# A change to a kernel

A Trainium2 kernel in Tile. Each change is traced through the code before it is run; then its result is given, and at the end why.

## The inputs

From the reference program:

~~~python
D_MODEL = 1024
BATCH = 1
SEQ = 2048
DEPTH = 1
PLE_DIM = 256
MIX_WIDTH = D_MODEL
GDN_WIDTH = MIX_WIDTH // 2
HGRN_WIDTH = MIX_WIDTH - GDN_WIDTH
HEAD_DIM = 128
GDN_HEADS = GDN_WIDTH // HEAD_DIM
HGRN_HEADS = HGRN_WIDTH // HEAD_DIM
CONV_WIDTH = 4
GDN_CHUNK = 64
HGRN_CHUNK = 16
D_FF = 4 * D_MODEL
EPS = 1e-6
OFF_GDN_QKV = 0
OFF_GDN_Z = OFF_GDN_QKV + 3 * GDN_WIDTH
OFF_GDN_A = OFF_GDN_Z + GDN_WIDTH
OFF_GDN_B = OFF_GDN_A + GDN_HEADS
OFF_HG_F = OFF_GDN_B + GDN_HEADS
OFF_HG_I = OFF_HG_F + HGRN_WIDTH
OFF_HG_Q = OFF_HG_I + HGRN_WIDTH
OFF_HG_G = OFF_HG_Q + HGRN_WIDTH
IN_COLS = OFF_HG_G + HGRN_WIDTH
kernel_name = 'hymba_gdn_hgrn2_sandwich_ple'
_drawn_inputs = setup_inputs
def setup_inputs(seed: int = 0) -> dict:
    key = jax.random.key(seed)
    ks = jax.random.split(key, 20)
    f32 = jnp.float32
    nrm = lambda k, shape, scale: scale * jax.random.normal(k, shape, f32)
    gain = lambda k, shape: 1.0 + 0.02 * jax.random.normal(k, shape, f32)
    return {
        'x': jax.random.normal(ks[0], (BATCH, SEQ, D_MODEL), f32),
        'p': jax.random.normal(ks[1], (DEPTH, BATCH, SEQ, PLE_DIM), f32),
        'pre_mix_norm': gain(ks[2], (DEPTH, D_MODEL)),
        'w_in': nrm(ks[3], (DEPTH, D_MODEL, IN_COLS), D_MODEL ** -0.5),
        'gdn_conv': nrm(ks[4], (DEPTH, CONV_WIDTH, 3 * GDN_WIDTH), CONV_WIDTH ** -0.5),
        'gdn_a_log': jnp.log(jax.random.uniform(ks[5], (DEPTH, GDN_HEADS), f32, 1.0, 16.0)),
        'gdn_dt_bias': nrm(ks[6], (DEPTH, GDN_HEADS), 0.1),
        'gdn_norm': gain(ks[7], (DEPTH, HEAD_DIM)),
        'hgrn_lb_logits': nrm(ks[8], (DEPTH, HGRN_WIDTH), 1.0),
        'hgrn_norm': gain(ks[9], (DEPTH, HEAD_DIM)),
        'w_out': nrm(ks[10], (DEPTH, MIX_WIDTH, D_MODEL), MIX_WIDTH ** -0.5),
        'post_mix_norm': gain(ks[11], (DEPTH, D_MODEL)),
        'pre_mlp_norm': gain(ks[12], (DEPTH, D_MODEL)),
        'w_mlp_up': nrm(ks[13], (DEPTH, D_MODEL, D_FF), D_MODEL ** -0.5),
        'w_mlp_down': nrm(ks[14], (DEPTH, D_FF, D_MODEL), D_FF ** -0.5),
        'post_mlp_norm': gain(ks[15], (DEPTH, D_MODEL)),
        'w_ple_proj': nrm(ks[16], (DEPTH, PLE_DIM, D_MODEL), PLE_DIM ** -0.5),
        'ple_norm': gain(ks[17], (DEPTH, D_MODEL)),
        'w_ple_gate': nrm(ks[18], (DEPTH, D_MODEL, D_MODEL), D_MODEL ** -0.5),
    }
def setup_inputs(seed=0):
    import zlib
    import numpy as np
    out = dict(_drawn_inputs(seed))
    spreads = {}
    factors = {'gdn_a_log': 4.188,
     'gdn_dt_bias': 8.0,
     'gdn_norm': 21.2,
     'hgrn_norm': 15.867,
     'post_mix_norm': 10.544,
     'pre_mlp_norm': 14.339,
     'post_mlp_norm': 18.501,
     'ple_norm': 36.394}
    for name, (base, spread) in spreads.items():
        noise = np.random.default_rng([zlib.crc32(name.encode()), seed]).standard_normal(out[name].shape)
        drawn = base * np.exp(spread * noise) if base else spread * noise
        out[name] = __import__('jax').numpy.asarray(drawn.astype(out[name].dtype))
    for name, factor in factors.items():
        out[name] = (out[name] * factor).astype(out[name].dtype)
    return out
~~~

## The kernel

This version passes the check below. Parts that the changes do not touch are left out, as marked.

~~~python
from contextlib import ExitStack
from functools import partial
import numpy as np
import concourse.bass as bass
import concourse.tile as tile
from concourse import mybir
from concourse._compat import with_exitstack
F32 = mybir.dt.float32
F32R = mybir.dt.float32r
BF16 = mybir.dt.bfloat16
U32 = mybir.dt.uint32
AF = mybir.ActivationFunctionType
ALU = mybir.AluOpType
AX = mybir.AxisListType
PSUM = bass.MemoryType.PSUM
DRAM = bass.MemoryType.DRAM
P = 128
T = 2048
D = 1024
KD = D // P
QT = 512
NQ = T // QT
NC = QT // P
FF = 4096
PLE = 256
EPS = 1e-6
LEVELS = (1, 2, 4, 8, 16, 32, 64)
SB = 32
NB = P // SB
GR = P // (NC * NB)
GC = SB // GR
R_PREMIX, R_POSTMIX, R_PREMLP, R_POSTMLP, R_PLE = 0, 8, 16, 24, 32
R_GNORM, R_HNORM, R_LB, R_CONV = 40, 41, 42, 46
N_ROWS = R_CONV + 48
C_IDENT, C_NEG, C_UNIT, C_MASK = 0, 1, 3, 4
N_CONST = C_MASK + len(LEVELS)
OUT_STEPS = (1, 5) + tuple(range(7, 15)) + (15, 25)
MLP_STEPS = (1, 5) + tuple(range(7, 25, 2))
A_STEPS = ((3, 6, 7, 8, 9, 10, 12, 14) + tuple(range(16, 24)) + (24, 26, 28, 30, 32, 34, 36)
           + tuple(o for c in range(38, 50, 3) for o in (c, c + 1.5, c + 2))
           + (50, 52, 54, 56, 57, 58, 60, 61))
I_STEPS = (22,)
B_STEPS = (24, 26, 28, 30, 32, 34, 36, 38, 40, 42, 43, 44, 45, 46, 48, 50, 52, 53, 54, 56, 57)
A_AHEAD = (-8, -6)
A_LAST = (A_STEPS[:16] + (24, 25, 27, 28, 29, 30, 31) + tuple(range(32, 44))
          + (44, 46, 48, 49, 50, 51, 53, 54))
B_LAST = tuple(range(24, 38)) + (39, 41, 42, 43, 44, 46, 47)
LAST = 44
# ... lines 49 to 64 left out
def trunk(ctx, tc, x, xT, pT, vecs, w_in, w_ab, gdn_a_log, gdn_dt_bias, w_out, w_up, w_down,
          w_ple, w_gate, consts, out):
    nc = tc.nc
    V, S, G, PE = nc.vector, nc.scalar, nc.gpsimd, nc.tensor
    c0 = ctx.enter_context(tc.tile_pool(name="c0", bufs=1))
    ra = ctx.enter_context(tc.tile_pool(name="ra", bufs=10))
    wctx = ctx.enter_context(ExitStack())
    wp = wctx.enter_context(tc.tile_pool(name="wp", bufs=3, side="right"))
    st = ctx.enter_context(tc.tile_pool(name="st", bufs=2))
    cp = ctx.enter_context(tc.tile_pool(name="cp", bufs=1))
    ones = cp.tile([P, P], F32R, name="ones")
    sm = ctx.enter_context(tc.tile_pool(name="sm", bufs=3))
    sm.tile([P, 16], F32, tag="pad", name="pad", bufs=1)
    dr = ctx.enter_context(tc.tile_pool(name="dr", bufs=1, space=DRAM))
    pm = ctx.enter_context(tc.tile_pool(name="pm", bufs=2, space=PSUM))
    pp = ctx.enter_context(tc.tile_pool(name="pp", bufs=4, space=PSUM))
    ph = pp
    po = ctx.enter_context(tc.tile_pool(name="po", bufs=2, space=PSUM))
    def bank(name, pool=None):
        return (pool or pm).tile([P, QT], F32, tag="ps", name=name)
    def blk(c):
        return slice(c * P, (c + 1) * P)
    mixers = ctx.enter_context(ExitStack())
    cm = mixers.enter_context(tc.tile_pool(name="cm", bufs=1))
    cst = cm.tile([P, N_CONST, P], F32, name="cst")
    rows = cp.tile([N_ROWS, P], F32, name="rows")
    dec = c0.tile([4, 2], F32, name="dec")
# ... lines 92 to 95 left out
    cols = cp.tile([P, N_ROWS], F32, name="cols")
    ple_w = c0.tile([P, KD], F32, name="ple_w")
    def col(r):
        return cols[:, r : r + 1]
    lg = cols[:, R_LB : R_LB + 4]
    lb = c0.tile([P, 4], F32, name="lb")
    lb1 = c0.tile([P, 4], F32, name="lb1")
    ha = c0.tile([P, 4], F32, name="ha")
    hna = c0.tile([P, 4], F32, name="hna")
    hb = c0.tile([P, 4], F32, name="hb")
    nexpa = c0.tile([4, 1], F32, name="nexpa")
# ... lines 107 to 121 left out
    mhalf = c0.tile([P, NC], F32, name="mhalf")
    V.memset(mhalf, -0.5)
    one = cm.tile([P, P], F32, name="one")
    V.memset(one, 1.0)
    V.tensor_copy(ones, one)
    def rsqrt(v):
        G.tensor_tensor(v, v, mhalf, ALU.pow)
    def split(t, eng, raw):
        S.activation(t[:, 0], raw, AF.Copy)
        eng.tensor_tensor(t[:, 1], raw, t[:, 0], ALU.subtract)
    def weights(name, src, k=KD):
        w = wp.tile([P, 2, k, P], F32R, tag="whl", name=f"w_{name}")
        raw = wp.tile([P, k, P], F32, tag="raw", name=f"raw_{name}", bufs=2)
        nc.sync.dma_start(raw, src)
        split(w, G, raw)
        return w
    cached, sumd = {}, {}
    def keep(key, w):
        c = dr.tile([P, 2 * KD * P], F32, name=f"cache_{key}")
        nc.sync.dma_start(c, w.bitcast(F32).rearrange("p h k n -> p (h k n)"))
        cached[key] = c
    def reload(key, name):
        w = wp.tile([P, 2, KD, P], F32R, tag="whl", name=f"w_{name}")
        nc.sync.dma_start(w.bitcast(F32).rearrange("p h k n -> p (h k n)"), cached[key])
        return w
    def gemm(ps, terms):
        n = len(terms)
        for i, (a, b) in enumerate(terms):
            PE.matmul(ps, a, b, start=i == 0, stop=i == n - 1)
    def project(ps, w, xt):
        terms = []
        for k, xk in enumerate(xt):
            terms += [(w[:, 0, k, :], xk[:, 0, :]), (w[:, 0, k, :], xk[:, 1, :]), (w[:, 1, k, :], xk[:, 0, :])]
        gemm(ps, terms)
    def operand(pool, src, name, scale=None, rsb=None, raw=None, stage=None):
        if raw is None:
            raw = stage.tile([P, QT], F32, tag="ld", name=f"raw_{name}", bufs=2)
            nc.sync.dma_start(raw, src)
        if scale is not None:
            V.scalar_tensor_tensor(raw, raw, scale, rsb, ALU.mult, ALU.mult)
        t = pool.tile([P, 2, QT], F32R, tag="ring", name=name)
        split(t, V, raw)
        return t
    def plain(t):
        return t[:, 1].bitcast(F32)
    def split_in_place(t):
        S.activation(t[:, 0], plain(t), AF.Copy)
        V.tensor_tensor(t[:, 1], plain(t), t[:, 0], ALU.subtract)
    def squares(acc, src, k, name, eng=V):
        if acc is None:
            acc = st.tile([P, QT], F32, tag="acc", name=f"acc_{name}", bufs=3)
            S.activation(acc, src, AF.Square)
        else:
            sq = st.tile([P, QT], F32, tag="sq", name=f"sq_{name}_{k}", bufs=1)
            S.activation(sq, src, AF.Square)
            eng.tensor_tensor(acc, acc, sq, ALU.add)
        return acc
    def spread(m, name):
        rd = dr.tile([1, QT], F32, name=f"rd_{name}")
        nc.sync.dma_start(rd.rearrange("o (p n) -> (o p) n", n=NC), m)
        return rd
    def spread_load(rd, name, pool=None, tag="rsb", bufs=2):
        rsb = (pool or st).tile([P, QT], F32, tag=tag, name=f"rsb_{name}", bufs=bufs)
        nc.sync.dma_start(rsb, rd.broadcast_to([P, QT]))
        return rsb
    def row_norm(acc, scale, eps, name):
        out = []
        for _ in norm_steps(acc, scale, eps, name, out.append):
            pass
        return out[0]
    def tok(q):
        return slice(q * QT, (q + 1) * QT)
    mixd = [[dr.tile([P, QT], F32, name=f"mixd{q}_{k}") for k in range(KD)] for q in range(NQ)]
    h1d = [[dr.tile([P, QT], F32, name=f"h1d{q}_{k}") for k in range(KD)] for q in range(NQ)]
    h2d = [[dr.tile([P, QT], F32, name=f"h2d{q}_{k}") for k in range(KD)] for q in range(NQ)]
    ed = [[dr.tile([P, QT], F32, name=f"ed{q}_{k}") for k in range(KD)] for q in range(NQ)]
    ple_r = [None] * NQ
    def norm_steps(acc, scale, eps, name, done, pool=None):
        hl = st.tile([P, 2, QT], F32R, tag="hl", name=f"hl_{name}", bufs=1)
# ... lines 201 to 207 left out
        sd = dr.tile([1, QT], F32, name=f"sd_{name}")
        nc.sync.dma_start(sd, row)
        yield
        m = sm.tile([P, NC], F32, tag="m", name=f"m_{name}")
# ... lines 212 to 216 left out
        rd = dr.tile([1, QT], F32, name=f"rd_{name}")
        nc.sync.dma_start(rd.rearrange("o (p n) -> (o p) n", n=NC), m)
        done(rd)
    def stage_ple(i, name):
        raw = wp.tile([P, KD, P], F32, tag="raw", name=f"raw_{name}", bufs=2)
        nc.sync.dma_start(raw.rearrange("p (d k) n -> p d k n", k=2),
                          w_ple[4 * i : 4 * i + 4].rearrange("d p k n -> p d k n"))
        def ready(eng):
            w = wp.tile([P, 2, KD, P], F32R, tag="whl", name=f"w_{name}")
            for half in range(2):
                sl = slice(half * KD // 2, (half + 1) * KD // 2)
                split(w[:, :, sl], eng, raw[:, sl])
            return w
        return ready
    def embed_tile(q, d, w, pt, accs, pool, bufs):
        ps = bank(f"mme_{q}_{d}")
        project(ps, w[:, :, 2 * (d % 4) : 2 * (d % 4) + 2], pt)
        e = pool.tile([P, QT], F32, tag="ld", name=f"e{q}_{d}", bufs=bufs)
        S.activation(e, ps, AF.Copy)
        accs[q] = squares(accs[q], ps, d, f"e{q}")
        return lambda: nc.sync.dma_start(ed[q][d], e)
    ctx.enter_context(tc.manual_schedule(engines={mybir.EngineType.PE}))
    x_r, xts, accs = {}, {0: []}, {0: None, 1: None}
    turn, second = [0], []
    def next_pool():
        turn[0] += 1
        return ra if (turn[0] - 1) % 28 < 10 else second[0]
    xin = {}
    def mix_operands(q):
        xin[q] = []
        for k in range(KD):
            t = next_pool().tile([P, 2, QT], F32R, tag="ring", name=f"mixT{q}_{k}")
            nc.sync.dma_start(plain(t), mixd[q][k])
            split_in_place(t)
            xin[q].append(t)
            yield
    order = [(q, d) for q in range(NQ) for d in range(KD)]
    staged_out, ready, rests, RAW, RESTS = {}, {}, {}, 3, 5
    def stage_out(j):
        if j < len(order) and (order[j][0] < RAW or order[j][1] < RESTS):
            raw = wp.tile([P, KD, P], F32, tag="raw", name=f"raw_out{j}", bufs=2)
            nc.sync.dma_start(raw, w_out[order[j][1]])
            staged_out[j] = raw
    def ready_out(j):
        if j >= len(order):
            return
        q, d = order[j]
        if j not in staged_out:
            ready[j] = reload(f"out{d}", f"out{j}")
            return
        w = ready[j] = wp.tile([P, 2, KD, P], F32R, tag="whl", name=f"w_out{j}")
        raw = staged_out.pop(j)
        if q < RAW:
            split(w, V, raw)
        else:
            nc.sync.dma_start(w[:, 1].bitcast(F32), rests[d])
            S.activation(w[:, 0], raw, AF.Copy)
        if q == 0 and d < RESTS:
            rests[d] = dr.tile([P, KD, P], F32, name=f"rest{d}")
            nc.sync.dma_start(rests[d], w[:, 1].bitcast(F32))
        elif q == 0:
            keep(f"out{d}", w)
    clock, agenda = [0], {}
    def tick():
        for gen in agenda.pop(clock[0], ()):
            next(gen, None)
        clock[0] += 1
    def half():
        for gen in agenda.pop(clock[0] - 0.5, ()):
            next(gen, None)
    with ExitStack() as ectx:
        es = ectx.enter_context(tc.tile_pool(name="es", bufs=1))
        with tc.manual_schedule(engines={mybir.EngineType.SP}):
            ple0 = stage_ple(0, "plea0")
            praw = [es.tile([P, 2, QT], F32, name=f"praw{q}") for q in range(2)]
            nc.sync.dma_start(praw[0], pT[:, tok(0)].rearrange("(k p) t -> p k t", p=P))
            rows4 = x[tok(0), :].rearrange("(p c) d -> p c d", c=NC)
            xs = es.tile([P, NC, D], F32, name="xs")
# ... lines 295 to 302 left out
            xraw = es.tile([P, KD, QT], F32, name="xraw")
# ... lines 304 to 309 left out
            ss = c0.tile([P, NC], F32, tag="ss", name="ss_x0", bufs=2)
# ... lines 311 to 331 left out
    with mixers as mctx:
        mp = mctx.enter_context(tc.tile_pool(name="mp", bufs=1))
        m2 = mctx.enter_context(tc.tile_pool(name="m2", bufs=2))
        def flat(t):
            return t.rearrange("p a b -> p (a b)")
        def mt(name, tag, bufs=1, shape=(P, NC, P)):
            return mp.tile(list(shape), F32, tag=tag, name=name, bufs=bufs)
        hist = mp.tile([P, 12, 3], F32, name="hist")
        bound = mp.tile([P, 12, 3], F32, name="bound")
        V.memset(bound, 0.0)
        um = {lev: mp.tile([P, NC // 2, P], F32, name=f"um{lev}") for lev in (5, 6)}
        part = {lev: mp.tile([P, NC // 2, P], F32, name=f"part{lev}") for lev in (5, 6)}
        xt_full = mp.tile([P, NC, P], F32, name="xt_full")
# ... lines 345 to 347 left out
        for h in range(8):
            s0 = mp.tile([P, P], F32, tag=f"S{h}", name=f"S{h}_0", bufs=2)
            V.memset(s0, 0.0)
            state[h] = s0
        def x_scale(q):
            ss2 = sm.tile([P, 2, NC], F32, tag="ss2", name=f"ss2_x{q}")
            rows4 = x[tok(q), :].rearrange("(p c) d -> p c d", c=NC)
            halves, loaded = [(c, a) for c in range(NC) for a in range(2)], []
            for i in range(len(halves) + 1):
                if i < len(halves):
                    c, a = halves[i]
                    t = m2.tile([P, QT], F32, tag="ld", name=f"xs{q}_{c}_{a}", bufs=2)
# ... lines 360 to 366 left out
            ss = c0.tile([P, NC], F32, tag="ss", name=f"ss_x{q}", bufs=2)
# ... lines 368 to 372 left out
        def stage(name, src, k=KD):
            raw = wp.tile([P, k, P], F32, tag="raw", name=f"raw_{name}", bufs=2)
            nc.sync.dma_start(raw, src)
            def ready():
                w = wp.tile([P, 2, k, P], F32R, tag="whl", name=f"w_{name}")
                split(w, V, raw)
                return w
            return ready
        def decays(ps, q):
            gb = mt(f"gb_{q}", "gb", 1, (36, QT))
            sp = m2.tile([4, QT], F32, tag="tmp", name=f"sp_{q}")
            se = m2.tile([4, QT], F32, tag="th", name=f"se_{q}")
# ... lines 385 to 395 left out
            gd = dr.tile([4, QT], F32, name=f"gd{q}")
# ... lines 397 to 406 left out
            gcol = sm.tile([P, NC, 36], F32, tag="gcol", name=f"gcol_{q}", bufs=2)
# ... lines 408 to 410 left out
        def boundary():
            w = cols[:, R_CONV : R_CONV + 36].rearrange("p (t j) -> p t j", t=3)
            V.tensor_tensor(bound, hist, w[:, 0, :, None].broadcast_to([P, 12, 3]), ALU.mult)
            for tap, n in ((1, 2), (2, 1)):
                t = sm.tile([P, 12, n], F32, tag="bt", name=f"bt{tap}", bufs=1)
                V.tensor_tensor(t, hist[:, :, tap:], w[:, tap, :, None].broadcast_to([P, 12, n]), ALU.mult)
                V.tensor_tensor(bound[:, :, :n], bound[:, :, :n], t, ALU.add)
        def conv_silu(ps, j, name, tag, bufs, back):
            acc = m2.tile([P, QT], F32, tag="tmp", name=f"acc_{name}")
# ... lines 420 to 425 left out
            y = m2.tile([P, QT], F32, tag=tag, name=f"y_{name}", bufs=bufs)
            def last():
                if back:
                    S.activation(even(y), even(acc), AF.Silu)
                    S.activation(odd(y), odd_back(acc), AF.Silu)
                else:
                    S.activation(y, acc, AF.Silu)
            call(clock[0] + 1, last)
            return y
        def by_pair(t):
            return t.rearrange("p (n two) i -> p n two i", two=2)
        def odd_back(t):
            return t.rearrange("p (n two b i) -> p n two b i", two=2, b=NB, i=SB)[:, :, 1, ::-1]
        def odd(t):
            return t.rearrange("p (n two b i) -> p n two b i", two=2, b=NB, i=SB)[:, :, 1]
        def even(t):
            return t.rearrange("p (n two i) -> p n two i", two=2, i=P)[:, :, 0]
        def turned(src, name, pool=None):
            ps = bank(f"t_{name}", pool)
            for c in range(NC):
                PE.transpose(ps[:, blk(c)], src[:, blk(c)], ident)
            return ps
        def gate(ps, name):
            zt = m2.tile([P, QT], F32, tag="zt", name=f"zt_{name}", bufs=4)
            S.activation(zt, ps, AF.Silu)
            return zt
        def finish(q, h, pso, zt, extra, eps, n):
            og = st.tile([P, QT], F32, tag="late", name=f"og_{n}")
            sq = st.tile([P, QT], F32, tag="acc", name=f"osq_{n}", bufs=3)
# ... lines 455 to 467 left out
        def rows_of(g):
            return slice(g * SB, (g + 1) * SB)
        def gdn_mixer(q, h, live):
# ... lines 471 to 477 left out
            cd = sm.tile([P, NC], F32, tag="cd", name=f"cd_{n}")
            tail = sm.tile([P, NC], F32, tag="tail", name=f"tail_{n}")
# ... lines 480 to 490 left out
            ssk = sm.tile([P, NC], F32, tag="ssk", name=f"ssk_{n}")
            rk = sm.tile([P, NC], F32, tag="rk", name=f"rk_{n}")
            cc = sm.tile([P, NC], F32, tag="cc", name=f"cc_{n}")
            ncc = sm.tile([P, NC], F32, tag="ncc", name=f"ncc_{n}")
            inv = sm.tile([P, NC], F32, tag="inv", name=f"inv_{n}")
            psk = turned(kT, f"k{n}", pp)
            ktail = mt(f"kt_{n}", "ktail", 2)
            for c in range(NC):
                junk = m2.tile([P, P], BF16, tag="jk", name=f"jk_{n}_{c}")
# ... lines 500 to 513 left out
            q2 = m2.tile([P, QT], F32, tag="q2", name=f"q2_{n}")
# ... lines 515 to 537 left out
            ud = dr.tile([NC, NB, SB, SB], F32, name=f"ud_{n}")
# ... lines 539 to 567 left out
            xd = dr.tile([NC, NB, SB, SB], F32, name=f"xd_{n}")
# ... lines 569 to 578 left out
            def pairs(out, lhsT, rhs):
                for p in range(2):
                    PE.matmul(out[:, p], lhsT[:, p], rhs[:, p], start=True, stop=True)
            def two(t):
                return t.rearrange("p (n two) i -> p n (two i)", two=2)
            def pair_bank(name):
                return bank(f"{name}_{n}", pp)[:, : QT // 2].rearrange("p (a i) -> p a i", a=2)
# ... lines 586 to 614 left out
            for c in range(NC):
# ... lines 616 to 618 left out
                r = m2.tile([P, P], F32, tag="r", name=f"r_{n}_{c}", bufs=1)
# ... lines 620 to 623 left out
                w = m2.tile([P, P], F32, tag="w", name=f"w_{n}_{c}")
# ... lines 625 to 628 left out
                s2 = mp.tile([P, P], F32, tag=f"S{h}", name=f"S_{n}_{c}", bufs=2)
# ... lines 630 to 634 left out
            yield from finish(q, h, pso, live.pop("z"), q2, EPS * EPS * P, n)
        def side(t, n, s, late):
            h = n // 2
            return bass.AP(t.tensor, t.offset + (s if late else 0),
                           [list(t.ap[0]), [h - s if late else h + s, 2], [2 * s, h // (2 * s)], [1, s]])
        def side_of_chunks(t, s, late):
            return bass.AP(t.tensor, t.offset + (s if late else 0),
                           [list(t.ap[0]), [QT // 2 - s if late else QT // 2 + s, 2], [P, 2], [2 * s, P // (2 * s)], [1, s]])
        def fold(dst, src, func, scale=1.0):
            for odd in range(2):
                t = src.rearrange("p (n two t) -> p n two t", two=2, t=P)[:, :, odd]
                S.activation(dst[:, odd * QT // 2 : (odd + 1) * QT // 2].rearrange("p (n t) -> p n t", t=P),
                             t[:, :, ::-1] if odd else t, func, scale=scale)
        def hgrn_mixer(q, h, live):
# ... lines 649 to 657 left out
            def by_half(t, s):
                return t.rearrange("p (a n s) -> p a n s", a=2, s=s)
# ... lines 660 to 668 left out
            for lev, s in enumerate(LEVELS):
# ... lines 670 to 695 left out
                if 2 * s < P:
                    keys = m2.tile([P, QT // 2], F32, tag="keys", name=f"keys_{n}_{lev}")
# ... lines 698 to 712 left out
            for c in range(NC):
# ... lines 714 to 718 left out
                s2 = mp.tile([P, P], F32, tag=f"S{4 + h}", name=f"S_{n}_{c}", bufs=2)
# ... lines 720 to 725 left out
        def to_k(ps, q, h, g, b):
            g["k"] = conv_silu(ps, 4 + h, f"kg{q}_{h}", "kT", 2, True)
        def to_q(ps, q, h, g, b):
            g["q"] = conv_silu(ps, h, f"qg{q}_{h}", "qT", 2, False)
        def to_v(ps, q, h, g, b):
            g["v"] = conv_silu(ps, 8 + h, f"vg{q}_{h}", "vT", 1, True)
        def to_z(ps, q, h, g, b):
            g["z"] = gate(ps, f"zg{q}_{h}")
        def to_f(ps, q, h, g, b):
            n = f"h{q}_{h}"
            th = m2.tile([P, QT], F32, tag="th", name=f"th_{n}")
            fold(th, ps, AF.Tanh, 0.5)
            f = m2.tile([P, QT], F32, tag="f", name=f"f_{n}", bufs=1)
            qk = m2.tile([P, 2, QT], F32, tag="qk", name=f"qk_{n}")
            S.activation(f, th, AF.Identity, scale=ha[:, h : h + 1], bias=hb[:, h : h + 1])
            S.activation(qk[:, 1], th, AF.Identity, scale=hna[:, h : h + 1], bias=ha[:, h : h + 1])
            b["f"], b["qk"] = f, qk
        def to_i(ps, q, h, g, b):
            iT = m2.tile([P, QT], F32, tag="tmp", name=f"iT_h{q}_{h}")
            fold(iT, ps, AF.Copy)
            b["i"] = iT
        def turn_i(q, h, b):
            n = f"h{q}_{h}"
            v = m2.tile([P, NC, P], F32, tag="v", name=f"v_{n}", bufs=2)
            S.activation(flat(v), turned(b.pop("i"), f"i{n}", ph), AF.Copy)
            b["v"] = v
            yield
        def to_hq(ps, q, h, g, b):
            fold(b["qk"][:, 0], ps, AF.Silu)
        def to_hg(ps, q, h, g, b):
            b["z"] = gate(ps, f"gh{q}_{h}")
        KINDS = ((4, to_k), (0, to_q), (8, to_v), (12, to_z), (16, to_f), (20, to_i), (24, to_hq), (28, to_hg))
        decay = {}
        works = []
        def at(t, gen, offsets):
            for o in offsets:
                agenda.setdefault(t + o, []).append(gen)
        def call(t, fn):
            def once():
                fn()
                yield
            at(t, once(), (0,))
        STEPS = SPT = 3
# ... lines 769 to 783 left out
        def stage_work(j):
            if j < len(works) and works[j][3] == 0:
                staged[j] = stage(works[j][0], works[j][2])
        def split_work(j):
            if j < len(works):
                split_w[j] = staged.pop(j)() if j in staged else reload(works[j][1], works[j][0])
        def keep_work(j):
            if works[j][3] == 0:
                keep(works[j][1], split_w[j])
        def load_x(q):
            rsb = spread_load(x_r[q], f"x{q}", m2, "rsx", 1)
            raws = {}
            def load(k):
                raws[k] = m2.tile([P, QT], F32, tag="ld", name=f"raw_xt{q}_{k}", bufs=2)
                nc.sync.dma_start(raws[k], xT[blk(k), tok(q)])
            def scale(k):
                V.scalar_tensor_tensor(raws[k], raws[k], col(R_PREMIX + k), rsb, ALU.mult, ALU.mult)
            def ready(k):
                t = ra.tile([P, 2, QT], F32R, tag="ring", name=f"xt{q}_{k}")
                split(t, V, raws.pop(k))
                xts[q].append(t)
# ... lines 805 to 808 left out
            for k in (2, 4):
                t = wp.tile([P, 2, QT], F32, tag="raw", name=f"raw_xt{q}_{k}", bufs=2)
# ... lines 811 to 825 left out
        def down_sums(g):
            a = [wp.tile([P, 2, QT], F32, tag="raw", name=f"wd{g}_{i}", bufs=2) for i in range(2)]
# ... lines 828 to 837 left out
            for i, names in enumerate((("2", "3"), ("4", "1"))):
                c = dr.tile([P, 2 * QT], F32, name=f"sumd{g}_{i}")
# ... lines 840 to 892 left out
            def first_outs():
                for j in range(2):
                    ps = held[j] = bank(f"mmo_0_{j}")
                    w = ready.pop(j)
                    for i in range(3 * KD):
                        k, term = i // 3, i % 3
                        PE.matmul(ps, w[:, term // 2, k, :], xin[0][k][:, term % 2, :], start=i == 0, stop=i == 3 * KD - 1)
                        if i % 8 == 7:
                            yield
# ... lines 902 to 921 left out
    second.append(ctx.enter_context(tc.tile_pool(name="rb", bufs=18, reuse_waits="tile")))
    f2 = ctx.enter_context(tc.tile_pool(name="f2", bufs=1, reuse_waits="tile"))
    octx = ctx.enter_context(ExitStack())
    tp = octx.enter_context(tc.tile_pool(name="tp", bufs=2, reuse_waits="tile"))
    beat = [0]
    def later(gen, offsets):
        for o in offsets:
            agenda.setdefault(clock[0] + o, []).append(gen)
    def mm(ps, a, b, start, stop):
        if beat[0] % 8 == 0:
            tick()
        beat[0] += 1
        PE.matmul(ps, a, b, start=start, stop=stop)
    def product(ps, w, xt, start=True, stop=True):
        terms = []
        for wk, xk in zip(w, xt):
            terms += [(wk[0], xk[:, 0, :]), (wk[0], xk[:, 1, :]), (wk[1], xk[:, 0, :])]
        n = len(terms)
        for i, (a, b) in enumerate(terms):
            mm(ps, a, b, start and i == 0, stop and i == n - 1)
    def columns(*tiles):
        return [(t[:, 0, k, :], t[:, 1, k, :]) for t in tiles for k in range(t.shape[2])]
    def ytile(name):
        return f2.tile([P, QT], F32, tag="y", name=name, bufs=16)
    def late(src, name):
        t = st.tile([P, QT], F32, tag="late", name=name)
        nc.sync.dma_start(t, src)
        return t
    h1_r = [None] * NQ
    def rstd_steps(acc, scale, eps, name, done, pool=None, home=None, wait=False):
        hl = st.tile([P, 2, QT], F32R, tag="hl", name=f"hl_{name}", bufs=1)
        split(hl, V, acc)
        yield
        ps = bank(f"nrm_{name}", pool or pp)
        PE.matmul(ps, ones, hl[:, 0, :], start=True, stop=False)
        PE.matmul(ps, ones, hl[:, 1, :], start=False, stop=True)
        r = home() if home else st.tile([P, QT], F32, tag="rsb", name=f"r_{name}", bufs=2)
        t = st.tile([P, QT], F32, tag="sq", name=f"rr_{name}", bufs=1)
        V.tensor_scalar(acc, ps, scale, eps, ALU.mult, ALU.add)
        S.activation(r, acc, AF.Ln)
        S.activation(r, r, AF.Exp, scale=-0.5)
        S.activation(t, r, AF.Square)
        V.tensor_tensor(t, t, acc, ALU.mult)
        V.tensor_scalar(t, t, -0.5, 1.5, ALU.mult, ALU.add)
        V.tensor_tensor(r, r, t, ALU.mult)
        if wait:
            yield
        done(r)
    def row_of(rows, q):
        def store(r):
            rows[q] = dr.tile([1, QT], F32, name=f"row{len(kept_rows)}")
            kept_rows.append(rows[q])
            nc.sync.dma_start(rows[q], r[0:1, :])
        return store
    kept_rows = []
    def residual(q, y_of, rsb, skip, gain, dst, name, sums=None):
        xk = late(skip(0), f"x{name}{q}_0")
        y = y_of(0)
        total, put = None, None
        for d in range(KD):
            yield
            if put:
                nc.sync.dma_start(*put)
            if d + 1 < KD:
                nxt, ynxt = late(skip(d + 1), f"x{name}{q}_{d + 1}"), y_of(d + 1)
            V.scalar_tensor_tensor(y, y, col(gain + d), rsb, ALU.mult, ALU.mult)
            V.tensor_tensor(y, y, xk, ALU.add)
            put = dst[d], y
            if sums is not None:
                total = squares(total, y, d, f"{sums}{q}")
            xk, y = nxt, ynxt
        yield
        nc.sync.dma_start(*put)
        return total
    def normed(q, ys, acc, skip, gain, dst, name, sums=None, pool=None):
        rd = []
        yield from rstd_steps(acc, 1.0 / D, EPS, f"{name}{q}", rd.append, pool)
        total = yield from residual(q, lambda d: ys[d], rd[0], skip, gain, dst, name, sums)
        if sums is not None:
            yield from rstd_steps(total, 1.0 / D, EPS, f"{sums}{q}", partial(h1_r.__setitem__, q), pool,
                                  lambda: tp.tile([P, QT], F32, tag="rsn", name=f"rn{q}"))
    o_r = {}
    def passed(q):
        rsb = spread_load(o_r[q], f"po{q}")
        def y_of(d):
            y = ytile(f"yp{q}_{d}")
            nc.sync.dma_start(y, yod[q][d])
            return y
        total = yield from residual(q, y_of, rsb, lambda d: xT[blk(d), tok(q)], R_POSTMIX, h1d[q], "p", "h")
        yield from rstd_steps(total, 1.0 / D, EPS, f"h{q}", row_of(h1_r, q), po, wait=True)
    def summed(q):
        total, y = None, late(yod[q][0], f"ys{q}_0")
        for d in range(KD):
            yield
            nxt = late(yod[q][d + 1], f"ys{q}_{d + 1}") if d + 1 < KD else None
            total = squares(total, y, d, f"o{q}")
            y = nxt
        yield
        yield from rstd_steps(total, 1.0 / D, EPS, f"o{q}", row_of(o_r, q), po, wait=True)
    yod = {q: [dr.tile([P, QT], F32, name=f"yod{q}_{d}") for d in range(KD)] for q in (2, 3)}
    def run(gen):
        for _ in gen:
            pass
    tops = {}
    def moving(half, n, k, raw):
        x = next_pool().tile([P, 2, QT], F32R, tag="ring", name=f"t{n}_{half}_{k}")
        split(x, V, raw)
        tops[half][n].append(x)
    def start_operands(half):
        tops[half] = {n: [] for n in ("11", "3", "1", "2", "21", "4", "22")}
    first_b = {}
    def early_operands():
        start_operands(0)
        for k in range(KD // 2):
            for n, kk in (("11", k), ("21", k + KD // 2)):
                b = first_b[kk] = ytile(f"be_{kk}")
                nc.sync.dma_start(b, h1d[0][kk])
                V.scalar_tensor_tensor(b, b, col(R_PREMLP + kk), h1_r[0], ALU.mult, ALU.mult)
                moving(0, n, k, b)
                yield
    def up_operands(half, rsb):
        qs = (2 * half, 2 * half + 1)
        early = half in tops
        if not early:
            start_operands(half)
        for k in range(KD // 2):
            n = f"{half}_{k}"
            b11, b21, b12, b22, t3, t2, t4 = (once(lambda i=i: ytile(f"b{i}_{n}")) for i in range(7))
            if early:
                b11, b21 = (lambda k=k: first_b[k]), (lambda k=k: first_b[k + KD // 2])
            for b, s, kk in ((b12, 1, k), (b22, 1, k + KD // 2), (b11, 0, k), (b21, 0, k + KD // 2)):
                if early and s == 0:
                    continue
                nc.sync.dma_start(b(), h1d[qs[s]][kk])
                V.scalar_tensor_tensor(b(), b(), col(R_PREMLP + kk), rsb[s], ALU.mult, ALU.mult)
            yield
            if not early:
# ... lines 1059 to 1074 left out
    def once(make):
        kept = []
        def get():
            if not kept:
                kept.append(make())
            return kept[0]
        return get
    prep, x = None, {}
    def u_block(n, t, raw):
        x[n] = t
        split(t.rearrange("p h k n -> p h (k n)"), V, raw)
    def two_blocks(*them):
        w = wp.tile([P, 2, KD, P], F32R, tag="whl", name=f"w_u{them[0][0]}")
        halves = [w[:, :, : KD // 2], w[:, :, KD // 2 :]]
        for t, it in zip(halves, them):
            if it:
                u_block(it[0], t, it[1])
        return halves[1]
    for j, (q, d) in enumerate(order):
        if d == 0:
            ys, acc = [], None
            if q < 2:
                later(mix_operands(q + 1), range(2, 18, 2))
            if q == 1:
                later(mix_operands(3), range(17, 25))
        ready_out(j + 2)
        stage_out(j + 3)
        if j == len(order) - 5:
            u_raw = [wp.tile([P, 2, QT], F32, tag="raw", name=f"u_raw{i}", bufs=2) for i in range(2)]
            a1, a2 = w_up[0], w_up[FF // P // 2]
            for t, i, src in ((u_raw[0], 0, a1[:, : KD // 2]), (u_raw[1], 1, a1[:, KD // 2 :]),
                              (u_raw[0], 1, a2[:, : KD // 2]), (u_raw[1], 0, a2[:, KD // 2 :])):
                nc.sync.dma_start(t[:, i].rearrange("p (k n) -> p k n", n=P), src)
        if j == len(order) - 2:
            two_blocks(("11", u_raw[0][:, 0]), ("12", u_raw[1][:, 1]))
# ... lines 1110 to 1115 left out
        if (q, d) == (2, 1):
            early = early_operands()
            later(early, range(11, 11 + KD))
        if prep is None and h1_r[1] is not None:
            run(early)
            prep = up_operands(0, h1_r)
            later(prep, range(0, 24, 1))
        if j in held:
            ps = held.pop(j)
        else:
            ps = bank(f"mmo_{q}_{d}", pp)
            product(ps, columns(ready.pop(j)), xin[q])
        y = ytile(f"yo{q}_{d}") if q < 2 else tp.tile([P, QT], F32, tag="stg", name=f"yo{q}_{d}")
        S.activation(y, ps, AF.Copy)
        if q < 2:
            acc = squares(acc, ps, d, f"o{q}")
        else:
            nc.sync.dma_start(yod[q][d], y)
        ys.append(y)
        if d == KD - 1 and q < 2:
            later(normed(q, ys, acc, lambda d, q=q: xT[blk(d), tok(q)], R_POSTMIX, h1d[q], "o", "h"), OUT_STEPS)
# ... lines 1137 to 1140 left out
    u_block("4", wp.tile([P, 2, KD // 2, P], F32R, tag="raw", name="w_u4", bufs=2), s4)
# ... lines 1142 to 1145 left out
    def block(name):
        return bp[0].tile([P, 2, KD // 2, P], F32R, tag="blk", name=name)
    NG = FF // P // 2
    def up_weights(half, g, x, ahead=False):
# ... lines 1150 to 1152 left out
        a = {}
        for k, src in (("11", a1[:, :kh]), ("21", a2[:, :kh]), ("22", a2[:, kh:]), ("12", a1[:, kh:])):
            a[k] = ytile(f"a{k}_{n}")
            nc.sync.dma_start(a[k].rearrange("p (k n) -> p k n", n=P), src)
        yield
        def to(k, raw):
            x[k] = block(f"wu{k}_{n}")
            split(x[k].rearrange("p h k n -> p h (k n)"), V, raw)
        if ahead:
            s1, s2, s4 = (ytile(f"s{i}_{n}") for i in (1, 2, 4))
            V.tensor_tensor(s1, a["21"], a["22"], ALU.add)
            V.tensor_tensor(a["21"], a["11"], a["21"], ALU.subtract)
# ... lines 1165 to 1190 left out
    STRASSEN_DOWN = True
    hidd = {}
    def keep_hidden(half, g, n, t):
        hidd[half, n, g] = dr.tile([P, QT], F32, name=f"hid{n}_{half}_{g}")
        nc.sync.dma_start(hidd[half, n, g], t)
    def down_quadrant(i, j, g):
        return w_down[blk(g + NG * j), i * D // 2 : (i + 1) * D // 2]
# ... lines 1198 to 1213 left out
    def up(half, g, x, between, together=False):
        n = f"{half}_{g}"
        t = tops[half]
        c = {}
        def add(new, old, ps):
            if old != new:
                c[new] = ytile(f"u{new}_{n}")
            V.tensor_tensor(c[new], c[old], ps, ALU.add)
        pools = (pp, pp, pm, po, pp, pp, pm, po)
        seven = (("11", "11"), ("12", "21"), ("2", "2"), ("3", "3"), ("22", "4"), ("1", "1"), ("4", "22"))
        for i, (w, m) in enumerate(seven):
            for gen in between.get(i, ()):
                next(gen, None)
            if i == 2 and stored:
                next(stored.pop(0), None)
            if i in (3, 6):
                k = "11" if i == 3 else "21"
                keep_hidden(half, g, k, c[k])
            if together and i == 2:
                rest = seven[2:]
                sums = [bank(f"u{w}_{n}", pool) for (w, m), pool in zip(rest, pools[2:])]
                for k in range(KD // 2):
                    for ps, (w, m) in zip(sums, rest):
                        product(ps, columns(x[w])[k : k + 1], t[m][k : k + 1], k == 0, k == KD // 2 - 1)
            if together and i >= 2:
                ps = sums[i - 2]
            else:
                ps = bank(f"u{w}_{n}", pools[i])
                product(ps, columns(x[w]), t[m])
            if i == 0:
                c["u"] = ytile(f"u_{n}")
                S.activation(c["u"], ps, AF.Copy)
            elif i == 1:
                add("11", "u", ps)
            elif i == 2:
                add("u", "u", ps)
            elif i == 3:
                add("22", "u", ps)
            elif i == 4:
                add("21", "22", ps)
            elif i == 5:
                add("22", "22", ps)
                add("u", "u", ps)
            else:
                add("u", "u", ps)
                c["12"] = c["u"]
            for k in {1: ("11",), 4: ("21",), 5: ("22",), 6: ("12",)}.get(i, ()):
                S.activation(c[k], c[k], AF.Relu)
                S.activation(c[k], c[k], AF.Square)
        gen = hidden(half, g, c)
        next(gen)
        stored.append(gen)
    if STRASSEN_DOWN:
        DOWN = (("11", "11"), ("12", "21"), ("2", "2"), ("3", "3"), ("22", "4"), ("1", "1"), ("4", "22"))
    else:
        DOWN = (("11", "11"), ("12", "21"), ("21", "11"), ("22", "21"), ("11", "12"), ("12", "22"), ("21", "12"),
                ("22", "22"))
    ND = len(DOWN) * NG
    LOOK = 3
    ring = {}
    def down_pair(half, j):
# ... lines 1275 to 1278 left out
        a = bp[0].tile([P, 2, QT], F32R, tag="blk", name=f"da_{half}_{j}")
# ... lines 1280 to 1286 left out
        b = bp[0].tile([P, 2, QT], F32R, tag="blk", name=f"db_{half}_{j}")
# ... lines 1288 to 1291 left out
    def down_pairs(half):
        for j in range(LOOK):
            down_pair(half, j)
            yield
    def down(half, between):
        qs = (2 * half, 2 * half + 1)
        acc = [None, None]
        y = {}
        def close(s, tiles):
            for d, t in enumerate(tiles):
                acc[s] = squares(acc[s], t, f"{len(y)}_{d}", f"y{qs[s]}", G)
        def end(s, pool):
            ys = y["11"] + y["21"] if s == 0 else y["12"] + y["22"]
            later(normed(qs[s], ys, acc[s], lambda d, q=qs[s]: h1d[q][d], R_POSTMLP, h2d[qs[s]], "y", pool=pool),
                  MLP_STEPS)
        def copies(ps, n):
            y[n] = [ytile(f"y{n}_{half}_{d}") for d in range(4)]
            for t, b in zip(y[n], ps):
                S.activation(t, b, AF.Copy)
        def sums(ps, n, m):
            new = y[m] if n == m else [ytile(f"y{n}_{half}_{d}") for d in range(4)]
            for t, u, b in zip(new, y[m], ps):
                V.tensor_tensor(t, u, b, ALU.add)
            y[n] = new
# ... lines 1316 to 1362 left out
    def gate_operands(q):
        xin[q] = []
        for k in range(KD):
            t = next_pool().tile([P, 2, QT], F32R, tag="ring", name=f"h2T{q}_{k}")
            nc.sync.dma_start(plain(t), h2d[q][k])
            split_in_place(t)
            xin[q].append(t)
            yield
    gated = {}
    def gate_weights(half, d):
        if d >= KD:
            half, d = half + 1, d - KD
        if half > 1:
            return
        gated[half, d] = []
        for k in range(2):
            raw = ytile(f"rg_{half}_{d}_{k}")
            nc.sync.dma_start(raw.rearrange("p (k n) -> p k n", n=P), w_gate[d][:, k * KD // 2 : (k + 1) * KD // 2])
            t = block(f"wg_{half}_{d}_{k}")
            split(t.rearrange("p h k n -> p h (k n)"), V, raw)
            gated[half, d].append(t)
    def first_gates():
        for d in range(2):
            gate_weights(0, d)
            yield
# ... lines 1388 to 1392 left out
    bp.append(ctx.enter_context(tc.tile_pool(name="bp", bufs=10, side="right", reuse_waits="tile")))
    run(gen)
    x = nxt
    for half in range(2):
        for g in range(NG):
            if half == 0 and g == 0:
                continue
            between = {}
# ... lines 1401 to 1407 left out
            if half == 0 and g in (2, 6):
                later(summed((g + 2) // 4 + 1), list(range(2, 20, 2)) + [20, 24, 28])
            if half == 0 and g in (5, 9):
                later(passed((g + 3) // 4), list(range(2, 38, 4)) + [40, 46, 50])
            up(half, g, x, between)
            x = nxt
        if half == 0:
# ... lines 1415 to 1418 left out
            for i in range(ND - 4, ND - 67, -3):
                between.setdefault(i, []).append(ops)
        else:
            gen = first_gates()
            between = {i: [gen] for i in (3, 1)}
            ops = [gate_operands(0), gate_operands(1)]
            for n, o in enumerate(ops):
                for i in range(56 - 8 * n, 56 - 8 * n - 9, -1):
                    between.setdefault(i, []).append(o)
        down(half, between)
        for v in between.values():
# ... lines 1430 to 1432 left out
    def embedded(q, d, rsb):
        t = bp[0].tile([P, 2, QT], F32, tag="blk", name=f"eg{q}_{d}")
        nc.sync.dma_start(t[:, 0], ed[q][d])
        V.scalar_tensor_tensor(t[:, 0], t[:, 0], ple_w[:, d : d + 1], rsb, ALU.mult, ALU.mult)
        return t
    rsb = {q: spread_load(ple_r[q], f"pg{q}", None, "acc", 3) for q in (0, 1)}
    es, puts = {(q, 0): embedded(q, 0, rsb[q]) for q in (0, 1)}, []
    for half in range(2):
        qs = (2 * half, 2 * half + 1)
        if half == 0:
            later(gate_operands(2), range(8, 24, 2))
            later(gate_operands(3), range(32, 48, 2))
        for d in range(KD):
            w = gated.pop((half, d))
# ... lines 1447 to 1476 left out
def tiles(w):
    k, n = w.shape
    return w.reshape(k // P, P, n // P, P).transpose(2, 1, 0, 3)
def kernel(x, p, pre_mix_norm, w_in, gdn_conv, gdn_a_log, gdn_dt_bias, gdn_norm, hgrn_lb_logits,
# ... lines 1481 to 1501 left out
    for name, v in given:
        v = np.ascontiguousarray(v)
        arrays[f"in_{name}_dram"] = v
        args.append(nc.dram_tensor(f"in_{name}_dram", v.shape, mybir.dt.from_np(v.dtype),
                                   kind="ExternalInput").ap())
    args.append(nc.dram_tensor("out_0_dram", (D, T), F32, kind="ExternalOutput").ap())
# ... lines 1508 to 1512 left out
~~~

## The check

Each version is built for the chip and then run in the instruction-level simulator with its race detector on. The run must end, and the outputs must be finite and agree with the reference within bounds. A version can fail by a data race, a semaphore race, a deadlock, NaN or inf, wrong values, a read of memory that it has not written, or a refusal by the build. The simulator fills memory that was never written with NaN and refuses most reads of bytes that still belong to an earlier tile. Tile gives a tile its slot at its first write; tiles of one tag take their slots in the order in which the code first writes them, while other ready work may be reordered; a deadlock over slots is found when the kernel is built.

## Change 1, to the kernel above

~~~diff
--- before.py
+++ after.py
@@ -34,7 +34,7 @@
 N_ROWS = R_CONV + 48
 C_IDENT, C_NEG, C_UNIT, C_MASK = 0, 1, 3, 4
 N_CONST = C_MASK + len(LEVELS)
-OUT_STEPS = (1, 5) + tuple(range(7, 15)) + (15, 25)
+OUT_STEPS = ((1, 4) + tuple(range(6, 22, 2)) + (21, 24), (2, 6) + tuple(range(7, 15)) + (15, 25))
 MLP_STEPS = (1, 5) + tuple(range(7, 25, 2))
 A_STEPS = ((3, 6, 7, 8, 9, 10, 12, 14) + tuple(range(16, 24)) + (24, 26, 28, 30, 32, 34, 36)
            + tuple(o for c in range(38, 50, 3) for o in (c, c + 1.5, c + 2))
@@ -251,7 +251,7 @@
             xin[q].append(t)
             yield
     order = [(q, d) for q in range(NQ) for d in range(KD)]
-    staged_out, ready, rests, RAW, RESTS = {}, {}, {}, 3, 5
+    staged_out, ready, rests, RAW, RESTS = {}, {}, {}, 3, 6
     def stage_out(j):
         if j < len(order) and (order[j][0] < RAW or order[j][1] < RESTS):
             raw = wp.tile([P, KD, P], F32, tag="raw", name=f"raw_out{j}", bufs=2)
@@ -974,7 +974,7 @@
             nc.sync.dma_start(rows[q], r[0:1, :])
         return store
     kept_rows = []
-    def residual(q, y_of, rsb, skip, gain, dst, name, sums=None):
+    def residual(q, y_of, rsb, skip, gain, dst, name, sums=None, late=late):
         xk = late(skip(0), f"x{name}{q}_0")
         y = y_of(0)
         total, put = None, None
@@ -993,10 +993,10 @@
         yield
         nc.sync.dma_start(*put)
         return total
-    def normed(q, ys, acc, skip, gain, dst, name, sums=None, pool=None):
+    def normed(q, ys, acc, skip, gain, dst, name, sums=None, pool=None, late=late):
         rd = []
         yield from rstd_steps(acc, 1.0 / D, EPS, f"{name}{q}", rd.append, pool)
-        total = yield from residual(q, lambda d: ys[d], rd[0], skip, gain, dst, name, sums)
+        total = yield from residual(q, lambda d: ys[d], rd[0], skip, gain, dst, name, sums, late)
         if sums is not None:
             yield from rstd_steps(total, 1.0 / D, EPS, f"{sums}{q}", partial(h1_r.__setitem__, q), pool,
                                   lambda: tp.tile([P, QT], F32, tag="rsn", name=f"rn{q}"))
@@ -1029,6 +1029,14 @@
         tops[half][n].append(x)
     def start_operands(half):
         tops[half] = {n: [] for n in ("11", "3", "1", "2", "21", "4", "22")}
+    x_ahead = []
+    def load_skip():
+        for d in range(KD):
+            x_ahead.append(ytile(f"xa_{d}"))
+            nc.sync.dma_start(x_ahead[d], xT[blk(d), tok(1)])
+            yield
+    def ready_x(src, name):
+        return x_ahead.pop(0)
     first_b = {}
     def early_operands():
         start_operands(0)
@@ -1113,6 +1121,8 @@
             V.tensor_tensor(s1, s1, a21, ALU.add)
             V.tensor_tensor(a21, a11, a21, ALU.subtract)
             u_block("3", b22, a21)
+        if (q, d) == (2, 0):
+            later(load_skip(), (0, 0, 1, 1, 2, 2, 3, 3))
         if (q, d) == (2, 1):
             early = early_operands()
             later(early, range(11, 11 + KD))
@@ -1133,7 +1143,8 @@
             nc.sync.dma_start(yod[q][d], y)
         ys.append(y)
         if d == KD - 1 and q < 2:
-            later(normed(q, ys, acc, lambda d, q=q: xT[blk(d), tok(q)], R_POSTMIX, h1d[q], "o", "h"), OUT_STEPS)
+            later(normed(q, ys, acc, lambda d, q=q: xT[blk(d), tok(q)], R_POSTMIX, h1d[q], "o", "h",
+                         late=ready_x if q else late), OUT_STEPS[q])
     b2 = two_blocks(("1", s1), None)
     V.tensor_tensor(a11, s1, a11, ALU.subtract)
     u_block("2", b2, a11)
@@ -1405,10 +1416,11 @@
             else:
                 pairs = down_pairs(half)
                 between = {i: [pairs] for i in (2, 4, 6)}
-            if half == 0 and g in (2, 6):
-                later(summed((g + 2) // 4 + 1), list(range(2, 20, 2)) + [20, 24, 28])
-            if half == 0 and g in (5, 9):
-                later(passed((g + 3) // 4), list(range(2, 38, 4)) + [40, 46, 50])
+            if half == 0 and g in (1, 8):
+                later(summed(2 + g // 8), list(range(2, 20, 2)) + [20, 29, 31])
+            if half == 0 and g in (4, 11):
+                later(passed(2 + g // 11), list(range(2, 38, 4)) + [40, 46, 50] if g == 4 else
+                      list(range(2, 29, 3)) + [31, 39, 43])
             up(half, g, x, between)
             x = nxt
         if half == 0:
~~~

### Trace

1. Hunks in order.
 - `OUT_STEPS` becomes a pair of step tuples. It alters ticks only.
 - `RESTS` goes from 5 to 6. It touches `raw` (bufs=2) and `whl` (bufs=3) in `wp`, DRAM `rest5`, and the use of cached `out5`.
 - `residual` and `normed` take a `late` argument.
 - New `x_ahead`, `load_skip`, `ready_x`: eight `ytile`s (`f2`, tag `y`, bufs=16).
 - `load_skip` is queued at (2,0) on offsets 0,0,1,1,2,2,3,3.
 - The `normed` call passes `ready_x` for q=1 and `OUT_STEPS[q]`.
 - `summed` moves to g=1 and 8, `passed` to g=4 and 11, with new offsets except for `passed` at g=4 (`late`, `acc`, `sq`, `hl`, `rsb`, `y`, and `po` banks).

2. Are the tuples long enough? `normed` makes these steps: split; norm plus first loads; bodies d=0..7 (eight steps); last put plus split; final norm. That is 12. `OUT_STEPS[0]` holds 2+8+2 = 12, since `range(6, 22, 2)` gives 6..20. `OUT_STEPS[1]` also holds 2+8+2 = 12. Both generators run to their end.

3. Clock. `mm` ticks every 8 matmuls and a `product` has 24, so each (q,d) from (0,2) on takes 3 ticks and each q from q=1 on takes 24. Let C be the clock after (0,7). Then (2,0) begins at C+24. `normed(0)` has its bodies at C+6..C+20, its last put at C+21, and sets `h1_r[0]` at C+24. `normed(1)` is queued at C+24: split C+26, norm C+30, bodies C+31..C+38, last put C+39, `h1_r[1]` at C+49.

4. Is `x_ahead` filled before `x_ahead.pop(0)`? `load_skip` gets two `next` calls per tick on C+24..C+27. Each call appends one tile and starts its DMA, so all eight exist by C+27. The first pop comes from `xk = late(skip(0), ...)` at C+30. No pop happens during filling, so `x_ahead[d]` indexes the tile just appended. Pops run 0..7 in the order of `nxt`, matching `d`. The source `xT[blk(d), tok(1)]` is the one that q=1's `skip` names, and the tile is F32 `[P, QT]` in SBUF like the old one. Data and order are right.

5. Are there 16 `y` slots for this? `yo0_0..7` and `yo1_0..7` fill all 16. `xa_0..7` need the slots of `yo0`, whose last access is `put = dst[d], y`, the last of them at C+21. That precedes `xa_0` at C+24 in code order, so each `xa` write waits only on work already issued. Under the old tuple the last `yo0` put was at C+15, so the new one still leaves 3 ticks.

6. Next `y` tiles: `early_operands`, queued at (2,1), clock C+27, offsets from 11, so from C+38. At that moment 8 `xa` and 8 `yo1` might be live. The agenda list of tick C+38 holds `normed(1)` first (queued at C+24), then `early`. `normed(1)`'s step there is body d=7, which reads `xa_7` last. So all eight `xa` tiles have had their last read before `be_0` is written, and `yo1_0..6` have their puts issued. The eight `be` tiles, two a tick up to C+41, find slots. Could their DMAs wait in a ring? They wait on V reads of `xa`, which wait on `r_o1`, hence on the norm matmul at C+30 and the split at C+26; none of these waits on a `be`. There is no cycle.

7. Does `early` have its inputs? `h1_r[0]` is set at C+24 (before, C+25), and `h1d[0]` is fully stored by C+21. The test `h1_r[1] is not None` is first true at the head of (3,1), clock C+51, as with the old final offset 25. `run(early)` and `prep` keep their place.

8. Shared `st` tags for `normed`. `hl` (bufs=1): `hl_h0` is split at C+21 and read by PE at C+24; `hl_o1` is split at C+26. They are in sequence. `acc` (bufs=3): at most `acc_h0` (to C+24), `acc_o1` (to C+30) and `acc_h1` (from C+31). `sq` (bufs=1) tiles begin and end inside one step. `rsb` holds `r_o0` until C+20 and `r_o1` from C+30. All fit.

9. `RESTS` = 6, first trips: for q=0, d=5 now takes `rests[d] = dr.tile(...)` with a DMA out of `w[:, 1]`, in place of `keep`. At q=3: `stage_out` stages j=24..29, and j=30, 31 (d=6, 7) go to `reload(f"out{d}")`, whose caches d=6, 7 still write. d=5 reads `rests[5]`, written under that name at q=0. The residual half is the same bytes, and `w[:, 0]` is re-rounded from the same raw weights.

10. `raw` slots near the end, a suspicion: j=29 is now staged just before `u_raw`. Raw 28 is staged at j=25 and consumed by `ready_out(28)` at j=26. Raw 29 is staged at j=26 and consumed by `ready_out(29)` at j=27, which stands above the test `j == len(order) - 5` (27). `u_raw0` takes the slot of raw 28, `u_raw1` that of raw 29. Both last reads precede in code order. `w_out29` needs the `whl` slot of `w_out26`, whose product ran at j=26. No wait points forward.

11. `late` argument binding. `late` is defined above `residual`, so the defaults bind. `residual(..., sums, late)` passes nine positionals in signature order. The caller in `down` gives no `late` and gets the old function. The only printed use of `OUT_STEPS` is `OUT_STEPS[q]` with q<2.

12. `summed`: 12 steps (first load, eight bodies, split, norm, store). Offsets: `range(2, 20, 2)` gives 9, plus 20, 29, 31 = 12. `passed`: 12 steps; g=4 has 9+3, and g=11 has `range(2, 29, 3)` = 2..26, 9, plus 31, 39, 43. Indices: `2 + g // 8` is 2 and 3; `2 + g // 11` is 2 and 3.

13. Is `o_r[q]` set before `spread_load(o_r[q], ...)`? One `up` is 7×12 = 84 matmuls, 10.5 ticks. From g=1 to g=4 is 252 matmuls, 31 or 32 ticks. `o_r[2]` is stored at U+31 (U the clock at g=1), and `passed(2)` starts at least at U+33. g=8 to g=11 is the same distance, so `o_r[3]` is also two ticks early at worst. A margin of two ticks is small but fixed by counting, as both run on one clock.

14. Overlaps. `passed(2)` has its last body near U+65, its split near U+71, norm near U+77, store near U+81; `summed(3)` starts near U+75. Both do not use `late` at once, nor `hl` (`hl_o3` comes near U+93). `acc_h2` and `acc_o3` together need 2 of 3. Overlap is less than under the old g=5 and g=6. `passed` holds two `y` tiles between steps at either spacing, because `put` is issued before `y_of(d + 1)`; the load on the ring in middle groups is unchanged.

15. Does `passed(3)` finish in time? Offset 43 against 5×10.5 = 52.5 ticks left of half 0: yes, `h1_r[3]` is stored inside g=15 and its last `y` put is at offset 31, before g=14. Norm banks come from `po` (bufs=2), where `up` uses only index 3, so both fit. The bodies of `hidden`, `up_weights` and part of the loop are left out; nothing printed makes them depend on these ticks.

16. Weighing: every new read has an earlier writer, every slot wait points backward, and no pool grows. The riskiest new access is the eight `xa` tiles beside `yo1` and `be` in 16 `y` slots. It closes on `later(early, range(11, 11 + KD))`, which puts `be_0` after body d=7 in the same tick. The forecast is that the version passes.

Verdict before the run: it passes the check (chance of passing: 90 in 100).

### Result

The version passed the check. It also gave the right result on a Trainium2 chip.

## Why change 1 passed

A near version deadlocked:

~~~text
DeadlockException: Deadlock detected!
Tile hl_o1_13052 (needed by I-13053, InstActivation from kernel.py::130) is waiting for a slot of tag 'hl' of pool 'st' (bufs=1); all of that tag's slots are held by hl_h0_13010.
Tile w_out20_13131 (needed by I-13132, InstActivation from kernel.py::130) is waiting for a slot of tag 'whl' of pool 'wp' (bufs=3); all of that tag's slots are held by w_out17_12973, w_out18_13030, w_out19_13082.
Tile raw_out22_13177 (needed by I-13178, InstDMACopy from kernel.py::258) is waiting for a slot of tag 'raw' of pool 'wp' (bufs=2); all of that tag's slots are held by raw_out20_13085, raw_out21_13134.
[cut]
~~~

From that version to this one:

~~~diff
--- before.py
+++ after.py
@@ -35,5 +35,5 @@
 C_IDENT, C_NEG, C_UNIT, C_MASK = 0, 1, 3, 4
 N_CONST = C_MASK + len(LEVELS)
-OUT_STEPS = ((1, 5) + tuple(range(7, 23, 2)) + (23, 33), (1, 5) + tuple(range(7, 15)) + (15, 25))
+OUT_STEPS = ((1, 4) + tuple(range(6, 22, 2)) + (21, 24), (2, 6) + tuple(range(7, 15)) + (15, 25))
 MLP_STEPS = (1, 5) + tuple(range(7, 25, 2))
 A_STEPS = ((3, 6, 7, 8, 9, 10, 12, 14) + tuple(range(16, 24)) + (24, 26, 28, 30, 32, 34, 36)
@@ -252,5 +252,5 @@
             yield
     order = [(q, d) for q in range(NQ) for d in range(KD)]
-    staged_out, ready, rests, RAW, RESTS = {}, {}, {}, 3, 5
+    staged_out, ready, rests, RAW, RESTS = {}, {}, {}, 3, 6
     def stage_out(j):
         if j < len(order) and (order[j][0] < RAW or order[j][1] < RESTS):
~~~

The place most easily broken is tag `hl` of pool `st`, `bufs=1`. `rstd_steps` writes `hl` with `split(hl, V, acc)`, yields, and frees it only by its two `PE.matmul` in a later step. PE order is fixed by `tc.manual_schedule(engines={mybir.EngineType.PE})`, so the code's tick order is PE's order. That rule comes from the code.

Let C be the clock when `normed(0)` is queued; `normed(1)` is queued at C+24. In the near version q=0 ended `(23, 33)`: `hl_h0` is written at C+23 and read at C+33. q=1 began `(1, 5)`: `hl_o1` is written at C+25 and its matmuls stand at C+29. PE would have to pass C+29 before reaching C+33, yet `hl_o1` needs the slot that only C+33 frees. The message names this wait: `hl_o1` waits, `hl_h0` holds.

The `whl` line fits. C+29 falls inside product 17, before its last 8 matmuls, so `w_out17` to `w_out19` stay held. `raw_out22` then waits on `raw_out20`, likely only a consequence.

Now `(21, 24)` frees `hl_h0` at C+24, and the q=1 tuple's leading `(2, 6)` writes `hl_o1` at C+26. The first wait ends before the second begins. `RESTS` does not touch `hl`.

The trace in hindsight. The forecast was right. Step 8 decided it: `hl_h0` split at C+21, read at C+24, `hl_o1` split at C+26, all recounted as correct; it left PE's fixed order unsaid. Step 16 put the riskiest place at the `y` slots; the near version's run shows it at `hl`. Recounting finds one false number. Step 6 has the eight `be` tiles written "two a tick up to C+41", but `early_operands` yields after each tile, so the eight offsets of `range(11, 11 + KD)` write one a tick, from C+38 to C+45. The slots are asked for more slowly than step 6 says, so its conclusion stands. Step 15's "before g=14" rests on left-out lines: offset 31 falls half a tick before g=14 or on its first matmul, depending on the beat phase after g=0, which is not printed. The pass settles step 13's two-tick margin, step 10's `raw` slots and the unprinted bodies in step 15 for this build.

To carry over. When step offsets of two overlapping generators change and they share a `bufs=1` tag read by a manually ordered engine, check on one clock that the first tile's last read precedes the second tile's reads on that engine.
